# A change to a kernel

A Trainium2 kernel in Tile for eight cores. Each change is traced through the code before it is run; then its result is given, and at the end why.

## The inputs

From the reference program:

~~~python
D_MODEL = 1024
BATCH = 1
SEQ = 512
DEPTH = 2
CHUNK = 64
N_MIXERS = 2
POOL_WINDOWS = (2, 4, 8, 16)
POOL_GROUPS = len(POOL_WINDOWS)
POOL_GW = D_MODEL // POOL_GROUPS
N_HEADS = 16
HEAD_DIM = D_MODEL // N_HEADS
LEFT_CHUNKS = 8
BAND_CHUNKS = LEFT_CHUNKS + 1
BAND = BAND_CHUNKS * CHUNK
REL_CLIP = 256
D_FF = 2816
CONV_W = 3
N_A = (DEPTH + 1) // 2
N_B = DEPTH // 2
EPS = 1e-6
kernel_name = "hybrid_pool_chunkattn_convffn"
_drawn_inputs = setup_float32
def setup_float32(seed: int = 0) -> dict:
    key = jax.random.key(0)
    ks = jax.random.split(key, 16)
    f32 = jnp.float32
    D, F = D_MODEL, D_FF
    nrm = lambda k, shape, s: jax.random.normal(k, shape, f32) * s
    return {
        "x": nrm(ks[0], (BATCH, SEQ, D), 1.0),
        "mix_norm": 1.0 + nrm(ks[1], (DEPTH, D), 0.02),
        "ffn_norm": 1.0 + nrm(ks[2], (DEPTH, D), 0.02),
        "pool_w": nrm(ks[3], (N_A, POOL_GROUPS, POOL_GW, POOL_GW), POOL_GW ** -0.5),
        "pool_b": nrm(ks[4], (N_A, D), 0.02),
        "pool_scale": 1.0 + nrm(ks[5], (N_A, D), 0.1),
        "attn_wqkv": nrm(ks[6], (N_B, D, 3 * D), D ** -0.5),
        "attn_q_norm": 1.0 + nrm(ks[7], (N_B, HEAD_DIM), 0.02),
        "attn_k_norm": 1.0 + nrm(ks[8], (N_B, HEAD_DIM), 0.02),
        "attn_rel_bias": nrm(ks[9], (N_B, N_HEADS, 2 * REL_CLIP + 1), 0.1),
        "attn_wo": nrm(ks[10], (N_B, D, D), D ** -0.5),
        "ffn_w_gate": nrm(ks[11], (DEPTH, D, F), D ** -0.5),
        "ffn_w_val": nrm(ks[12], (DEPTH, D, F), D ** -0.5),
        "ffn_conv_w": nrm(ks[13], (DEPTH, CONV_W, F), CONV_W ** -0.5),
        "ffn_conv_b": nrm(ks[14], (DEPTH, F), 0.02),
        "ffn_w_out": nrm(ks[15], (DEPTH, F, D), F ** -0.5),
    }
def setup_float32(seed=0):
    import zlib
    import numpy as np
    out = dict(_drawn_inputs(seed))
    spreads = {}
    factors = {'mix_norm': 3.529,
     'ffn_norm': 3.197,
     'pool_b': 2.811,
     'attn_q_norm': 8.0,
     'attn_k_norm': 8.0,
     'attn_rel_bias': 6.862,
     'ffn_conv_b': 4.829}
    for name, (base, spread) in spreads.items():
        noise = np.random.default_rng([zlib.crc32(name.encode()), seed]).standard_normal(out[name].shape)
        drawn = base * np.exp(spread * noise) if base else spread * noise
        out[name] = __import__('jax').numpy.asarray(drawn.astype(out[name].dtype))
    for name, factor in factors.items():
        out[name] = (out[name] * factor).astype(out[name].dtype)
    return out
def setup_inputs():
    return {k: jnp.asarray(v).astype(jnp.bfloat16) for k, v in setup_float32(0).items()}
~~~

## The kernel

This version passes the check below. Lines that stand in the diff are not repeated here, as marked.

~~~python
import ml_dtypes
import numpy as np
import concourse.bass as bass
from concourse import mybir
# ... lines 5 to 10 stand in the diff
G = [list(range(8))]
NB, TB, TS, HALO = 2, 256, 32, 16
W = HALO + TS
EPS = 1e-6
FT = [(0, 128), (128, 128), (256, 96)]
NCH = 4
def input_shard_spec():
    c = ("core_a", "core_b", "hbm")
    return {
        "attn_rel_bias": (None, c, None),
        "ffn_w_gate": (None, None, c),
        "ffn_w_val": (None, None, c),
        "ffn_conv_w": (None, None, c),
        "ffn_conv_b": (None, c),
# ... lines 25 to 44 stand in the diff
    with (
# ... lines 46 to 52 stand in the diff
    ):
        _body(tc, nc, ins, out, sb, tmp, car, pg, py, pz, dr)
# ... lines 55 to 95 stand in the diff
    V.memset(ones[:], 1.0)
    pw = T([128, 4, 2, 256], BF, "pw")
    SP.dma_start(out=pw[:], in_=ins["pool_w"][0].rearrange("g (c p) d -> p g c d", p=128))
    wg, wv, wo = [], [], []
    for l in range(2):
        wg.append(T([128, 8, 352], BF, f"wg{l}"))
        wv.append(T([128, 8, 352], BF, f"wv{l}"))
        wo.append(T([128, 3, 1024], BF, f"wo{l}"))
    def load_ffn(l):
        SP.dma_start(out=wg[l][:], in_=ins["ffn_w_gate"][l].rearrange("(k p) f -> p k f", p=128))
        SP.dma_start(out=wv[l][:], in_=ins["ffn_w_val"][l].rearrange("(k p) f -> p k f", p=128))
        SP.dma_start(out=wo[l][:, 0:2, :], in_=ins["ffn_w_out"][l, 0:256, :].rearrange("(k p) d -> p k d", p=128))
# ... lines 108 to 163 stand in the diff
        def rstd_from(ps, shape, n, name, T=T):
            ln = T(shape, F32, name + "_ln")
            S.activation(ln[:], ps, ACT.Ln, bias=eps[0:shape[0], :], scale=1.0 / n)
# ... lines 167 to 173 stand in the diff
            V.tensor_mul(xg[:], xr, g.unsqueeze(2).to_broadcast([128, 8, TS]))
# ... lines 175 to 228 stand in the diff
                for c in range(2):
# ... lines 230 to 236 stand in the diff
        x1 = []
        for b in range(NB):
# ... lines 239 to 307 stand in the diff
            qf = qk[:].rearrange("p i r t -> p i (r t)")
            sq = T3([128, 2, TB], BF, f"qsq{b}")
            S.activation(sq[:], qf, ACT.Square)
            ss = py.tile([128, 2, TB], F32, name="qss", tag="py")
            PE.matmul(ss[:].rearrange("p i t -> p (i t)"), blk, sq[:].rearrange("p i t -> p (i t)"), start=True, stop=True)
            r = rstd_from(ss[:], [128, 2, TB], 64, f"qr{b}", T3)
            qn = T3([128, TB], HF, f"qn{b}")
            stt(qn[:], qf[:, 0, :], gq[:], r[:, 0, :], ALU.mult, ALU.mult)
            for h in range(2):
                hs = slice(h * 64, h * 64 + 64)
                stt(kpad[h][hs, b * TB:(b + 1) * TB], qf[hs, 1, :], gk[hs, :], r[hs, 1, :], ALU.mult, ALU.mult)
            vt = pg.tile([128, 8, TS], F32, name="vt", tag="pg")
            for k in range(8):
                PE.matmul(vt[:], wqkv[:, k, 2, :], hsrc[:, :, k, :], start=(k == 0), stop=(k == 7))
            vs = T([128, TB], HF, f"vs{b}")
# ... lines 323 to 329 stand in the diff
            po = pz.tile([128, TB], F32, name="po", tag="pz")
            for h in range(2):
                pr = T3([128, 2, nk * 128], HF, f"p{b}_{h}")
                dg = T3([128, 2, 128], HF, f"dg{b}_{h}")
# ... lines 334 to 340 stand in the diff
                    V.reduce_max(mx[:], sc[:, 0:n], axis=AX.X, negate=True)
                    sm = T([128, 1], F32, f"sm{b}_{h}_{t}")
# ... lines 343 to 349 stand in the diff
                    last = kk + 2 == nk
                    for j in range(2):
                        for t in range(2):
                            if last and j == 1 and t == 0:
                                continue
                            PE.matmul(pp_[:, j, t * 128:(t + 1) * 128], pr[:, t, (kk + j) * 128:(kk + j + 1) * 128], dg[:, t, :], start=True, stop=True)
                    if last:
                        V.tensor_copy(pt[:, kk, :], pp_[:, 0, :])
                        S.copy(pt[:, kk + 1, 128:256], pp_[:, 1, 128:256])
                    else:
                        S.copy(pt[:, kk:kk + 2, :], pp_[:])
                for kk in range(nk):
                    q0 = 128 if kk == nk - 1 else 0
                    PE.matmul(
                        po[:, q0:TB], vpad[h][:, kk, :], pt[:, kk, q0:TB],
                        start=(h == 0 and kk == 0), stop=(h == 1 and kk == nk - 1),
# ... lines 366 to 372 stand in the diff
                for r in range(8):
                    PE.matmul(pa[:, d, :], wat[:, r, d * 128:(d + 1) * 128], orecv[b][:, r, :], start=(r == 0), stop=(r == 7))
# ... lines 375 to 412 stand in the diff
~~~

## The check

Each version is built for the chip and then run in the instruction-level simulator with its race detector on. The run must end, and the outputs must be finite and agree with the reference within bounds. A version can fail by a data race, a semaphore race, a deadlock, NaN or inf, wrong values, a read of memory that it has not written, or a refusal by the build. The simulator fills memory that was never written with NaN and refuses most reads of bytes that still belong to an earlier tile. Tile gives a tile its slot at its first write; tiles of one tag take their slots in the order in which the code first writes them, while other ready work may be reordered; a deadlock over slots is found when the kernel is built. The race detector takes semaphore waits and drains, with what follows from them, as order. Queue order serves between TensorE's matmuls and transposes, except in the row-tile case below; on another engine it does not order a compute instruction's write after an earlier compute instruction's read, whatever the distance. It also counts as data races, when nothing orders them, two engines on one PSUM bank and 32-partition quadrant, reads included; two matmuls from different row tiles of one tiling mode into one bank and quadrant; and two Pool instructions in which different Q7 cores both read or both write the same 16 partitions, the cores being counted from each operand's start partition. A wait on an engine's compute instruction covers its earlier compute instructions. Most reads of SBUF or PSUM bytes last written under another tensor's name are refused, padding included.

## Change 1, to the kernel above

~~~diff
--- before.py
+++ after.py
@@ -5,6 +5,7 @@
 BF = mybir.dt.bfloat16
 HF = mybir.dt.float16
 F32 = mybir.dt.float32
+I32 = mybir.dt.int32
 ACT = mybir.ActivationFunctionType
 ALU = mybir.AluOpType
 AX = mybir.AxisListType
@@ -25,20 +26,26 @@
         "ffn_w_out": (None, c, None),
     }
 def _tables():
-    inv = np.zeros((8, NB, 4, TS), np.float32)
-    msk = np.ones((8, NB * W), np.float32)
+    win = np.zeros((8, NB * W, 4, NB * TS), np.float32)
     for r in range(8):
         for b in range(NB):
             for g, w in enumerate((2, 4, 8, 16)):
                 for j in range(TS):
-                    inv[r, b, g, j] = 1.0 / min(b * TB + r * TS + j + 1, w)
-    msk[0, :HALO] = 0.0
+                    t = b * TB + r * TS + j
+                    n = min(t + 1, w)
+                    for i in range(n):
+                        win[r, b * W + HALO + j - i, g, b * TS + j] += 1.0 / n
+                    win[r, b * W + HALO + j, g, b * TS + j] -= 1.0
     eye = np.eye(128, dtype=np.float32)
     blk = np.zeros((128, 128), np.float32)
     blk[:64, :64] = 1.0
     blk[64:, 64:] = 1.0
-    const = np.concatenate([eye, eye[::-1], blk], axis=1).astype(ml_dtypes.bfloat16)
-    return inv.reshape(8, -1), msk, const
+    sel = np.zeros((128, NB * TS), np.float32)
+    for b in range(NB):
+        for j in range(TS):
+            sel[b * W + HALO + j, b * TS + j] = 1.0
+    const = np.concatenate([sel, eye, eye[::-1], blk], axis=1).astype(np.float16)
+    return win.reshape(8, NB * W, -1).astype(np.float16), const
 def kernel(tc, ins, outs):
     nc = tc.nc
     out = outs[0]
@@ -46,7 +53,7 @@
         tc.sbuf_pool(name="sb", bufs=1) as sb,
         tc.sbuf_pool(name="tmp", bufs=3) as tmp,
         tc.sbuf_pool(name="car", bufs=6) as car,
-        tc.psum_pool(name="pg", bufs=3) as pg,
+        tc.psum_pool(name="pg", bufs=6) as pg,
         tc.psum_pool(name="py", bufs=3) as py,
         tc.psum_pool(name="pz", bufs=2) as pz,
         tc.tile_pool(name="dr", bufs=1, space=bass.MemoryType.DRAM) as dr,
@@ -55,41 +62,38 @@
 def _body(tc, nc, ins, out, sb, tmp, car, pg, py, pz, dr):
     PE, V, S, P, SP = nc.tensor, nc.vector, nc.scalar, nc.gpsimd, nc.sync
     stt = V.scalar_tensor_tensor
-    pid = nc.partition_id()
-    inv_np, msk_np, const_np = _tables()
-    inv_d = nc.inline_tensor(inv_np, name="t_inv")
-    msk_d = nc.inline_tensor(msk_np, name="t_msk")
+    T = lambda shape, dt, name: sb.tile(shape, dt, name=name)
+    pid = SP.partition_id()
+    win_np, const_np = _tables()
+    win_d = nc.inline_tensor(win_np, name="t_win")
     const_d = nc.inline_tensor(const_np, name="t_const")
-    T = lambda shape, dt, name: sb.tile(shape, dt, name=name)
+    cst = T([128, 448], HF, "cst")
+    S.dma_start(out=cst[:], in_=const_d[:, :])
+    sel, idh, anti, blk = cst[0:NB * W, 0:64], cst[:, 64:192], cst[:, 192:320], cst[:, 320:448]
     x = ins["x"]
     xt = T([NB * W, 1024], BF, "xt")
+    SP.dma_start(out=xt[W:2 * W, :], in_=x[0, bass.ds(pid * TS + (TB - HALO), W), :])
     SP.dma_start(out=xt[HALO:W, :], in_=x[0, bass.ds(pid * TS, TS), :])
-    SP.dma_start(out=xt[W:2 * W, :], in_=x[0, bass.ds(pid * TS + (TB - HALO), W), :])
     SP.dma_start(out=xt[0:HALO, :], in_=x[0, bass.ds(((pid + 15) % 16) * TS + HALO, HALO), :])
-    cst = T([128, 384], BF, "cst")
-    S.dma_start(out=cst[:], in_=const_d[:, :])
-    ident, anti, blk = cst[:, 0:128], cst[:, 128:256], cst[:, 256:384]
-    idh = T([128, 128], HF, "idh")
-    V.tensor_copy(idh[:], ident)
+    win = T([NB * W, 4, NB * TS], HF, "win")
+    SP.dma_start(out=win[:].rearrange("p g t -> p (g t)"), in_=win_d[bass.ds(pid, 1), :, :].rearrange("o p c -> (o p) c"))
     prm = T([50, 128], BF, "prm")
     S.dma_start(out=prm[0:16, :], in_=ins["mix_norm"].rearrange("l (k p) -> (l k) p", p=128))
-    S.dma_start(out=prm[16:32, :], in_=ins["ffn_norm"].rearrange("l (k p) -> (l k) p", p=128))
+    S.preload_act_table_set("natural_log_exp_and_others")
     S.dma_start(out=prm[32:40, :], in_=ins["pool_b"].rearrange("l (k p) -> (l k) p", p=128))
     S.dma_start(out=prm[40:48, :], in_=ins["pool_scale"].rearrange("l (k p) -> (l k) p", p=128))
+    P.dma_start(out=prm[16:32, :], in_=ins["ffn_norm"].rearrange("l (k p) -> (l k) p", p=128))
     for i, n in enumerate(("attn_q_norm", "attn_k_norm")):
-        for h in range(2):
-            S.dma_start(out=prm[48 + i:49 + i, h * 64:h * 64 + 64], in_=ins[n][:, :])
+        src = ins[n][:, :]
+        P.dma_start(
+            out=prm[48 + i:49 + i, :].rearrange("o (h d) -> o h d", h=2),
+            in_=src.unsqueeze(1).to_broadcast([1, 2, 64]),
+        )
     cwr = T([8, 352], BF, "cwr")
-    S.dma_start(out=cwr[0:6, :], in_=ins["ffn_conv_w"].rearrange("l j f -> (l j) f"))
-    S.dma_start(out=cwr[6:8, :], in_=ins["ffn_conv_b"][:, :])
-    msk = T([NB * W, 1], F32, "msk")
-    S.dma_start(out=msk[:], in_=msk_d[bass.ds(pid, 1), :].rearrange("o p -> p o"))
-    inv = T([128, NB, 4, TS], F32, "inv")
-    S.dma_start(
-        out=inv[:].rearrange("p b g t -> p (b g t)"),
-        in_=inv_d[bass.ds(pid, 1), :].to_broadcast([128, NB * 4 * TS]),
-    )
-    S.preload_act_table_set("natural_log_exp_and_others")
+    P.dma_start(out=cwr[0:6, :], in_=ins["ffn_conv_w"].rearrange("l j f -> (l j) f"))
+    P.dma_start(out=cwr[6:8, :], in_=ins["ffn_conv_b"][:, :])
+    tab = T([2, 513], BF, "tab")
+    P.dma_start(out=tab[:], in_=ins["attn_rel_bias"][0, :, :])
     eps = T([128, 1], F32, "eps")
     V.memset(eps[:], EPS)
     ones = T([128, 128], BF, "ones")
@@ -108,56 +112,44 @@
         SP.dma_start(out=wo[l][0:96, 2, :], in_=ins["ffn_w_out"][l, 256:352, :])
     load_ffn(0)
     wqkv = T([128, 8, 3, 128], BF, "wqkv")
-    for i in range(3):
-        SP.dma_start(
-            out=wqkv[:, :, i, :],
-            in_=ins["attn_wqkv"][0, :, bass.ds(pid * 128 + i * 1024, 128)].rearrange("(k p) c -> p k c", p=128),
-        )
     wat = T([128, 8, 1024], BF, "wat")
-    SP.dma_start(out=wat[:], in_=ins["attn_wo"][0].rearrange("(r p) d -> p r d", p=128))
-    load_ffn(1)
-    pp = pz.tile([128, 50], BF, name="pp", tag="pz")
-    PE.transpose(pp[:], prm[:], ident[0:50, 0:50])
+    def load_attn(gate):
+        P.tensor_copy(wqkv[0:1, 0, :, 0:1].rearrange("p i c -> p (i c)"), gate)
+        P.tensor_copy(wat[0:1, 0, 0:1], gate[:, 0:1])
+        for i in range(3):
+            SP.dma_start(
+                out=wqkv[:, :, i, :],
+                in_=ins["attn_wqkv"][0, :, bass.ds(pid * 128 + i * 1024, 128)].rearrange("(k p) c -> p k c", p=128),
+            )
+        SP.dma_start(out=wat[:], in_=ins["attn_wo"][0].rearrange("(r p) d -> p r d", p=128))
+    def gated_ffn1(gate):
+        for t in (wg[1], wv[1], wo[1]):
+            P.tensor_copy(t[0:1, 0:3, 0:1].rearrange("p i c -> p (i c)"), gate)
+        load_ffn(1)
+    pp = pz.tile([128, 50], F32, name="pp", tag="pz")
+    PE.matmul(pp[:], prm[:], idh[0:50, 0:50], start=True, stop=True)
     prT = T([128, 50], F32, "prT")
     V.tensor_copy(prT[:], pp[:])
-    cT = T([128, 3, 8], F32, "cT")
-    for ft, (f0, fn) in enumerate(FT):
-        pc = pz.tile([128, 8], BF, name="pc", tag="pz")
-        PE.transpose(pc[0:fn, :], cwr[:, f0:f0 + fn], ident[0:8, 0:8])
-        V.tensor_copy(cT[0:fn, ft, :], pc[0:fn, :])
     g_mix = [prT[:, 0:8], prT[:, 8:16]]
     g_ffn = [prT[:, 16:24], prT[:, 24:32]]
     p_b, p_s = prT[:, 32:40], prT[:, 40:48]
     gk = prT[:, 49:50]
-    gq = T([128, 1], F32, "gq")
-    V.tensor_scalar_mul(gq[:], prT[:, 48:49], 0.125)
-    tab = T([2, 513], BF, "tab")
-    S.dma_start(out=tab[:], in_=ins["attn_rel_bias"][0, :, :])
-    rv = T([2, 640], BF, "rv")
-    V.tensor_copy(rv[:, 0:255], tab[:, 512:513].to_broadcast([2, 255]))
-    V.tensor_copy(rv[:, 255:639], tab[:, 129:513][:, ::-1])
-    V.memset(rv[:, 639:640], 0.0)
-    rvd = dr.tile([2, 640], BF, name="rvd")
-    S.dma_start(out=rvd[:], in_=rv[:])
-    bias = T([128, 2, 512], BF, "bias")
-    for h in range(2):
-        src = rvd[h:h + 1, 0:512]
-        S.dma_start(out=bias[:, h, :], in_=bass.AP(src.tensor, src.offset, [[1, 128], [1, 512]]))
-    V.memset(bias[64:128, :, 448:512], -1e30)
     hall = [[T([128, 8, 8, TS], HF, f"hall{s}_{b}") for b in range(NB)] for s in range(3)]
-    recv = [[T([128, NCH, 8, 2 * TS], HF, f"recv{l}_{b}") for b in range(NB)] for l in range(2)]
+    recv0 = [T([128, NCH, 8, 2 * TS], HF, f"recv0_{b}") for b in range(NB)]
+    recv1 = [T([128, 2, 8, 128], HF, f"recv1_{b}") for b in range(NB)]
+    xrecv = [T([128, 8, TS], HF, f"xrecv{b}") for b in range(NB)]
     orecv = [T([128, 8, TS], HF, f"orecv{b}") for b in range(NB)]
-    gath = [dr.tile([TB, 1024], BF, name=f"gath{b}") for b in range(NB)]
-    kpad = [T([128, 512], BF, f"kpHF{h}") for h in range(2)]
-    vpad = [T([128, 4, 128], BF, f"vpHF{h}") for h in range(2)]
+    gath = [T([128, 2, 8, 128], BF, f"gath{b}") for b in range(NB)]
+    kpad = [T([128, 512], HF, f"kp{h}") for h in range(2)]
+    vpad = [T([128, 4, 128], HF, f"vp{h}") for h in range(2)]
     for h in range(2):
         P.memset(kpad[h][:], 0.0)
         P.memset(vpad[h][:], 0.0)
-    shared = [t[:] for s in hall for t in s] + [t[:] for l in recv for t in l] + [t[:] for t in orecv] + [t[:] for t in gath]
-    nsem = 3 * NB + 2 * NB * NCH + NB + NB
+    shared = [t[:] for s in hall for t in s] + [t[:] for l in (recv0, recv1, xrecv, orecv, gath) for t in l]
+    nsem = 3 * NB + NB * NCH + 2 * NB + NB + NB + 2 * NB
     with tc.collective(replica_groups=G, shared_outs=shared, sems=nsem) as cc:
         sems = list(cc.sems)
-        def xchg(dst, src, kind, pat, tile):
+        def xchg(dst, src, kind, pat):
             s = sems.pop(0)
             inc = cc.remote_dma_broadcast_einops(dst, src, remote_sem=s, **{kind: pat})
             cc.wait_inc(s, inc, acquire=[dst])
@@ -167,7 +159,18 @@
             r = T(shape, F32, name + "_r")
             S.activation(r[:], ln[:], ACT.Exp, scale=-0.5)
             return r
-        def norm_send(xr, g, dst, name):
+        def rstd_newton(ps, shape, n, name):
+            v = T(shape, F32, name + "_v")
+            V.tensor_scalar(v[:], ps, 1.0 / n, EPS, ALU.mult, ALU.add)
+            y = T(shape, F32, name + "_y")
+            V.tensor_scalar(y[:].bitcast(I32), v[:].bitcast(I32), -0.5, float(0x5F3759DF), ALU.mult, ALU.add)
+            s = T(shape, F32, name + "_s")
+            for _ in range(2):
+                V.tensor_mul(s[:], v[:], y[:])
+                stt(s[:], s[:], -0.5, y[:], ALU.mult, ALU.mult)
+                stt(y[:], s[:], 1.5, y[:], ALU.add, ALU.mult)
+            return y
+        def norm_send(xr, g, dst, name, newton=False):
             sq = tmp.tile([128, 8, TS], BF, name="nsq", tag="nsq")
             S.activation(sq[:], xr, ACT.Square)
             xg = tmp.tile([128, 8, TS], F32, name="nxg", tag="nxg")
@@ -175,54 +178,37 @@
             ss = pz.tile([128, TS], F32, name="ss", tag="pz")
             for k in range(8):
                 PE.matmul(ss[:], ones[:], sq[:, k, :], start=(k == 0), stop=(k == 7))
-            r = rstd_from(ss[:], [128, TS], 1024, name)
+            r = (rstd_newton if newton else rstd_from)(ss[:], [128, TS], 1024, name)
             hb = T([128, 8, TS], HF, name + "_h")
             V.tensor_mul(hb[:], xg[:], r[:].unsqueeze(1).to_broadcast([128, 8, TS]))
-            xchg(dst[:], hb[:], "repeat", "R p k t -> S p R k t", None)
+            xchg(dst[:], hb[:], "repeat", "R p k t -> S p R k t")
+            return hb
         st_cm = tc.sbuf_pool(name="st", bufs=1)
         st = st_cm.__enter__()
         T2 = lambda shape, dt, name: st.tile(shape, dt, name=name)
         sqx = T2([NB * W, 1024], BF, "sqx")
-        ssx = T2([NB * W, 1], F32, "ssx")
-        S.activation(sqx[:], xt[:], ACT.Square, accum_out=ssx[:])
-        rx = rstd_from(ssx[:], [NB * W, 1], 1024, "rx")
-        rm = T2([NB * W, 1], F32, "rm")
-        V.tensor_mul(rm[:], rx[:], msk[:])
+        ssx = T2([NB * W, 2], F32, "ssx")
+        S.activation(sqx[:, 0:512], xt[:, 0:512], ACT.Square, accum_out=ssx[:, 0:1])
+        stt(sqx[:, 512:], xt[:, 512:], 1.0, xt[:, 512:], ALU.mult, ALU.mult, accum_out=ssx[:, 1:2])
+        sst = T2([NB * W, 1], F32, "sst")
+        V.tensor_add(sst[:], ssx[:, 0:1], ssx[:, 1:2])
+        rx = rstd_from(sst[:], [NB * W, 1], 1024, "rx")
         hx = T2([NB * W, 1024], HF, "hx")
-        V.tensor_scalar_mul(hx[:], xt[:], rm[:])
-        px = py.tile([128, 8, NB * W], BF, name="px", tag="py")
+        V.tensor_scalar_mul(hx[:, 0:512], xt[:, 0:512], rx[:])
+        S.mul(hx[:, 512:], xt[:, 512:], rx[:])
+        px = py.tile([128, 8, NB * TS], F32, name="px", tag="py")
         for k in range(8):
-            PE.transpose(px[:, k, :], xt[:, k * 128:(k + 1) * 128], ident[0:NB * W, 0:NB * W])
-        ph = py.tile([128, 8, NB * W], HF, name="ph", tag="py")
-        for k in range(8):
-            PE.transpose(ph[:, k, :], hx[:, k * 128:(k + 1) * 128], idh[0:NB * W, 0:NB * W])
-        xpb = T2([128, 8, NB, TS], F32, "xpb")
+            PE.matmul(px[:, k, :], xt[:, k * 128:(k + 1) * 128], sel, start=True, stop=True)
         pbs = T2([128, 8], F32, "pbs")
         V.tensor_mul(pbs[:], p_b, p_s)
-        for b in range(NB):
-            V.tensor_add(
-                xpb[:, :, b, :],
-                px[:, :, b * W + HALO:(b + 1) * W],
-                pbs[:].unsqueeze(2).to_broadcast([128, 8, TS]),
-            )
-        hT = T2([128, 8, NB, W], F32, "hT")
-        V.tensor_mul(
-            hT[:].rearrange("p k b w -> p k (b w)"),
-            ph[:],
-            g_mix[0].unsqueeze(2).to_broadcast([128, 8, NB * W]),
-        )
-        cur, sh = hT, 1
-        yb = T2([128, 8, NB, TS], HF, "yb")
-        for g in range(4):
-            k0 = 2 * g
-            nxt = T2([128, 8 - k0, NB, W], F32, f"win{g}")
-            lo = 2 * sh - 1
-            V.tensor_add(nxt[:, :, :, lo:], cur[:, cur.shape[1] - (8 - k0):, :, lo:], cur[:, cur.shape[1] - (8 - k0):, :, lo - sh:W - sh])
-            m = tmp.tile([128, 2, NB, TS], F32, name="wm", tag="wm")
-            for b in range(NB):
-                V.tensor_mul(m[:, :, b, :], nxt[:, 0:2, b, HALO:], inv[:, b, g, :].unsqueeze(1).to_broadcast([128, 2, TS]))
-            V.tensor_sub(yb[:, k0:k0 + 2], m[:], hT[:, k0:k0 + 2, :, HALO:])
-            cur, sh = nxt, sh * 2
+        xpb = T2([128, 8, NB * TS], F32, "xpb")
+        V.tensor_add(xpb[:], px[:], pbs[:].unsqueeze(2).to_broadcast([128, 8, NB * TS]))
+        ph = py.tile([128, 8, NB * TS], F32, name="ph", tag="py")
+        for k in range(8):
+            PE.matmul(ph[:, k, :], hx[:, k * 128:(k + 1) * 128], win[:, k // 2, :], start=True, stop=True)
+        yb = T2([128, 8, NB * TS], HF, "yb")
+        for k0 in (0, 4):
+            V.tensor_mul(yb[:, k0:k0 + 4], ph[:, k0:k0 + 4], g_mix[0][:, k0:k0 + 4].unsqueeze(2).to_broadcast([128, 4, NB * TS]))
         pm = pz.tile([128, 8, NB * TS], F32, name="pm", tag="pz")
         for g in range(4):
             for d in range(2):
@@ -230,7 +216,7 @@
                     PE.matmul(
                         pm[:, 2 * g + d, :],
                         pw[:, g, c, d * 128:(d + 1) * 128],
-                        yb[:, 2 * g + c].rearrange("p b t -> p (b t)"),
+                        yb[:, 2 * g + c],
                         start=(c == 0),
                         stop=(c == 1),
                     )
@@ -239,69 +225,108 @@
             tm = T2([128, 8, TS], F32, f"x1m{b}")
             V.tensor_mul(tm[:], pm[:, :, b * TS:(b + 1) * TS], p_s.unsqueeze(2).to_broadcast([128, 8, TS]))
             xb = T([128, 8, TS], F32, f"x1_{b}")
-            V.tensor_add(xb[:], tm[:], xpb[:, :, b, :])
+            V.tensor_add(xb[:], tm[:], xpb[:, :, b * TS:(b + 1) * TS])
             x1.append(xb)
-            norm_send(xb[:], g_ffn[0], hall[0][b], f"n0_{b}")
+            hb = norm_send(xb[:], g_ffn[0], hall[0][b], f"n0_{b}")
+        load_attn(hb[0:1, 0, 0:3])
         st_cm.__exit__(None, None, None)
+        cT = T([128, 3, 8], F32, "cT")
+        for ft, (f0, fn) in enumerate(FT):
+            pc = pz.tile([128, 8], F32, name="pc", tag="pz")
+            PE.matmul(pc[0:fn, :], cwr[:, f0:f0 + fn], idh[0:8, 0:8], start=True, stop=True)
+            V.tensor_copy(cT[0:fn, ft, :], pc[0:fn, :])
+        gq = T([128, 1], F32, "gq")
+        V.tensor_scalar_mul(gq[:], prT[:, 48:49], 0.125)
+        rv = T([2, 640], BF, "rv")
+        P.tensor_copy(rv[:, 0:255], tab[:, 512:513].to_broadcast([2, 255]))
+        P.tensor_copy(rv[:, 255:639], tab[:, 129:513][:, ::-1])
+        P.memset(rv[:, 639:640], 0.0)
+        rvd = dr.tile([2, 640], BF, name="rvd")
+        S.dma_start(out=rvd[:], in_=rv[:])
+        bias = T([128, 2, 512], BF, "bias")
+        src = rvd[0:2, 0:512]
+        S.dma_start(out=bias[:, :, 0:448], in_=bass.AP(src.tensor, src.offset, [[1, 128], [640, 2], [1, 448]]))
+        src = rvd[0:2, 448:512]
+        S.dma_start(out=bias[0:64, :, 448:512], in_=bass.AP(src.tensor, src.offset, [[1, 64], [640, 2], [1, 64]]))
+        P.memset(bias[64:128, :, 448:512], -1e30)
         late_cm = tc.sbuf_pool(name="late", bufs=1)
         late = late_cm.__enter__()
         T3 = lambda shape, dt, name: late.tile(shape, dt, name=name)
-        carry = {}
-        def ffn_up(l, b, hsrc):
+        acc = [[T([128, 2 + NB * TB], HF, f"a{l}_{ft}") for ft in range(3)] for l in range(2)]
+        for l in range(2):
+            for ft in range(3):
+                P.memset(acc[l][ft][:, 0:2], 0.0)
+        def gates(l, b, hsrc):
+            cs = []
+            for ft, (f0, fn) in enumerate(FT):
+                gp = pg.tile([128, 8, TS], F32, name="gp", tag="pg")
+                for k in range(8):
+                    PE.matmul(gp[0:fn], wg[l][:, k, f0:f0 + fn], hsrc[:, :, k, :], start=(k == 0), stop=(k == 7))
+                a = acc[l][ft][0:fn, b * TB:]
+                S.copy(a[:, 2:TB + 2], gp[0:fn].rearrange("p r t -> p (r t)"))
+                w = lambda j: cT[0:fn, ft, j:j + 1]
+                c = car.tile([128, TB], F32, name="c", tag="c")
+                V.tensor_scalar(c[0:fn], a[:, 2:TB + 2], w(3 * l + 2), w(6 + l), ALU.mult, ALU.add)
+                stt(c[0:fn], a[:, 1:TB + 1], w(3 * l + 1), c[0:fn], ALU.mult, ALU.add)
+                stt(c[0:fn], a[:, 0:TB], w(3 * l), c[0:fn], ALU.mult, ALU.add)
+                S.activation(c[0:fn], c[0:fn], ACT.Silu)
+                cs.append(c)
+            return cs
+        def vals(l, b, hsrc, cs):
             us = []
             for ft, (f0, fn) in enumerate(FT):
-                gv = pg.tile([128, 2, 8, TS], F32, name="gv", tag="pg")
-                for i, w in enumerate((wg[l], wv[l])):
-                    for k in range(8):
-                        PE.matmul(gv[0:fn, i], w[:, k, f0:f0 + fn], hsrc[:, :, k, :], start=(k == 0), stop=(k == 7))
-                ga = gv[0:fn, 0].rearrange("p r t -> p (r t)")
-                va = gv[0:fn, 1].rearrange("p r t -> p (r t)")
-                a = car.tile([128, TB + 2], F32, name="a", tag="a")
-                if b == 0:
-                    P.memset(a[:, 0:2], 0.0)
-                else:
-                    P.tensor_copy(a[0:fn, 0:2], carry[l, ft][0:fn, TB:TB + 2])
-                carry[l, ft] = a
-                S.copy(a[0:fn, 2:], ga)
-                c = tmp.tile([128, TB], F32, name="c", tag="c")
-                S.activation(c[0:fn], ga, ACT.Identity, bias=cT[0:fn, ft, 6 + l:7 + l], scale=cT[0:fn, ft, 3 * l + 2:3 * l + 3])
-                stt(c[0:fn], a[0:fn, 1:TB + 1], cT[0:fn, ft, 3 * l + 1:3 * l + 2], c[0:fn], ALU.mult, ALU.add)
-                stt(c[0:fn], a[0:fn, 0:TB], cT[0:fn, ft, 3 * l:3 * l + 1], c[0:fn], ALU.mult, ALU.add)
-                e = tmp.tile([128, TB], F32, name="e", tag="e")
-                S.activation(e[0:fn], c[0:fn], ACT.Exp, scale=-1.0)
-                cv = tmp.tile([128, TB], F32, name="cv", tag="cv")
-                V.tensor_mul(cv[0:fn], c[0:fn], va)
+                vp = pg.tile([128, 8, TS], F32, name="vp", tag="pg")
+                for k in range(8):
+                    PE.matmul(vp[0:fn], wv[l][:, k, f0:f0 + fn], hsrc[:, :, k, :], start=(k == 0), stop=(k == 7))
                 u = car.tile([128, TB], HF, name="u", tag="u")
-                d = tmp.tile([128, TB], F32, name="d", tag="d")
-                V.tensor_scalar_add(d[0:fn], e[0:fn], 1.0)
-                V.reciprocal(d[0:fn], d[0:fn])
-                V.tensor_mul(u[0:fn], cv[0:fn], d[0:fn])
+                V.tensor_mul(u[0:fn], cs[ft][0:fn], vp[0:fn].rearrange("p r t -> p (r t)"))
                 us.append(u)
             return us
-        def ffn_down(l, b, us):
-            send = (T if l == 0 else T3)([128, NCH, 8, 2 * TS], HF, f"send{l}_{b}")
+        def down0(b, us):
+            send = T([128, NCH, 8, 2 * TS], HF, f"send0_{b}")
             for c in range(NCH):
                 yo = py.tile([128, 2, TB], F32, name="yo", tag="py")
                 for i in range(2):
                     d = 2 * c + i
                     for ft, (f0, fn) in enumerate(FT):
-                        PE.matmul(yo[:, i, :], wo[l][0:fn, ft, d * 128:(d + 1) * 128], us[ft][0:fn, :], start=(ft == 0), stop=(ft == 2))
+                        PE.matmul(yo[:, i, :], wo[0][0:fn, ft, d * 128:(d + 1) * 128], us[ft][0:fn, :], start=(ft == 0), stop=(ft == 2))
                 eng = V.tensor_copy if c % 2 == 0 else S.copy
                 eng(
                     send[:, c].rearrange("p s (k t) -> p k s t", k=2),
                     yo[:].rearrange("p k (s t) -> p k s t", s=8),
                 )
-                xchg(recv[l][b][:, c], send[:, c], "rearrange", "R p S f -> S p R f", None)
+                xchg(recv0[b][:, c], send[:, c], "rearrange", "R p S f -> S p R f")
+        def down1(b, us):
+            send = T3([128, 2, 8, 128], HF, f"send1_{b}")
+            for t in range(2):
+                for hf in range(2):
+                    yo = py.tile([128, 512], F32, name="yo1", tag="py")
+                    for ft, (f0, fn) in enumerate(FT):
+                        PE.matmul(yo[:], us[ft][0:fn, t * 128:(t + 1) * 128], wo[1][0:fn, ft, hf * 512:(hf + 1) * 512], start=(ft == 0), stop=(ft == 2))
+                    eng = V.tensor_copy if hf == 0 else S.copy
+                    eng(send[:, t, 4 * hf:4 * hf + 4, :].rearrange("p s d -> p (s d)"), yo[:])
+                xchg(recv1[b][:, t], send[:, t], "rearrange", "R p S f -> S p R f")
+        def finish_block(b):
+            fin = T([128, 2, 128], BF, f"fin{b}")
+            for t in range(2):
+                fo = pz.tile([128, 128], F32, name="fo", tag="pz")
+                PE.matmul(fo[:], xrecv[b][:, 4 * t:4 * t + 4, :].rearrange("p r t -> p (r t)"), idh, start=True, stop=False)
+                for r in range(8):
+                    PE.matmul(fo[:], idh, recv1[b][:, t, r, :], start=False, stop=(r == 7))
+                V.tensor_copy(fin[:, t, :], fo[:])
+                xchg(gath[b][:, t], fin[:, t], "repeat", "R p f -> S p R f")
+                t0 = b * TB + t * 128
+                SP.dma_start(out=out[0, t0:t0 + 128, :], in_=gath[b][:, t].rearrange("p r f -> p (r f)"))
         def reduce_add(l, b, xr, name):
             red = pz.tile([128, 8, TS], F32, name="red", tag="pz")
             for c in range(NCH):
                 for r in range(8):
-                    PE.matmul(red[:, 2 * c:2 * c + 2, :].rearrange("p k t -> p (k t)"), ident, recv[l][b][:, c, r, :], start=(r == 0), stop=(r == 7))
+                    PE.matmul(red[:, 2 * c:2 * c + 2, :].rearrange("p k t -> p (k t)"), idh, recv0[b][:, c, r, :], start=(r == 0), stop=(r == 7))
             xn = T([128, 8, TS], F32, name)
             V.tensor_add(xn[:], red[:], xr)
             return xn
         def attn(b, hsrc):
-            qk = pg.tile([128, 2, 8, TS], F32, name="qk", tag="pg")
+            qk = py.tile([128, 2, 8, TS], F32, name="qk", tag="py")
             for i in range(2):
                 for k in range(8):
                     PE.matmul(qk[:, i], wqkv[:, k, i, :], hsrc[:, :, k, :], start=(k == 0), stop=(k == 7))
@@ -323,7 +348,7 @@
             S.copy(vs[:], vt[:].rearrange("p r t -> p (r t)"))
             vv = pz.tile([128, 2, 128], HF, name="vv", tag="pz")
             for t in range(2):
-                PE.transpose(vv[:, t, :], vs[:, t * 128:(t + 1) * 128], idh[:])
+                PE.transpose(vv[:, t, :], vs[:, t * 128:(t + 1) * 128], idh)
             for h in range(2):
                 V.tensor_copy(vpad[h][:, 2 * b:2 * b + 2, h * 64:h * 64 + 64], vv[:, :, h * 64:h * 64 + 64])
             nk = 2 * b + 2
@@ -334,7 +359,7 @@
                 for t in range(2):
                     i = 2 * b + t
                     n = (i + 1) * 128
-                    sc = pg.tile([128, 512], F32, name="sc", tag="pg")
+                    sc = py.tile([128, 512], F32, name="sc", tag="py")
                     PE.matmul(sc[:, 0:n], anti, bias[:, h, 512 - n:512], start=True, stop=False)
                     PE.matmul(sc[:, 0:n], qn[:, t * 128:(t + 1) * 128], kpad[h][:, 0:n], start=False, stop=True)
                     mx = T([128, 1], F32, f"mx{b}_{h}_{t}")
@@ -343,7 +368,7 @@
                     S.activation(pr[:, t, 0:n], sc[:, 0:n], ACT.Exp, bias=mx[:], accum_out=sm[:])
                     rc = T([128, 1], F32, f"rc{b}_{h}_{t}")
                     V.reciprocal(rc[:], sm[:])
-                    V.tensor_scalar_mul(dg[:, t, :], ident, rc[:])
+                    V.tensor_scalar_mul(dg[:, t, :], idh, rc[:])
                 pt = T3([128, nk, 256], HF, f"pt{b}_{h}")
                 for kk in range(0, nk, 2):
                     pp_ = py.tile([128, 2, 256], F32, name="ptp", tag="py")
@@ -366,7 +391,7 @@
                     )
             ob = T([128, 8, TS], HF, f"ob{b}")
             V.tensor_copy(ob[:].rearrange("p s t -> p (s t)"), po[:])
-            xchg(orecv[b][:], ob[:], "rearrange", "R p S f -> S p R f", None)
+            xchg(orecv[b][:], ob[:], "rearrange", "R p S f -> S p R f")
         def attn_out(b, xr, name):
             pa = pz.tile([128, 8, TS], F32, name="pa", tag="pz")
             for d in range(8):
@@ -375,38 +400,35 @@
             xn = T([128, 8, TS], F32, name)
             V.tensor_add(xn[:], pa[:], xr)
             return xn
-        for b in range(NB):
-            us = ffn_up(0, b, hall[0][b])
-            ffn_down(0, b, us)
-        x2 = []
-        for b in range(NB):
-            xn = reduce_add(0, b, x1[b][:], f"x2_{b}")
-            x2.append(xn)
-            norm_send(xn[:], g_mix[1], hall[1][b], f"n1_{b}")
-        for b in range(NB):
-            attn(b, hall[1][b])
-        x3 = []
-        for b in range(NB):
+        h0, h1, h2 = hall
+        cA = gates(0, 0, h0[0])
+        uA = vals(0, 0, h0[0], cA)
+        cB = gates(0, 1, h0[1])
+        down0(0, uA)
+        uB = vals(0, 1, h0[1], cB)
+        x2 = [None, None]
+        x2[0] = reduce_add(0, 0, x1[0][:], "x2_0")
+        norm_send(x2[0][:], g_mix[1], h1[0], "n1_0")
+        down0(1, uB)
+        x2[1] = reduce_add(0, 1, x1[1][:], "x2_1")
+        hb = norm_send(x2[1][:], g_mix[1], h1[1], "n1_1")
+        gated_ffn1(hb[0:1, 0, 0:3])
+        def out_norm(b, newton):
             xn = attn_out(b, x2[b][:], f"x3_{b}")
+            norm_send(xn[:], g_ffn[1], h2[b], f"n2_{b}", newton)
             x3b = T([128, 8, TS], HF, f"x3b{b}")
             P.tensor_copy(x3b[:], xn[:])
-            x3.append(x3b)
-            norm_send(xn[:], g_ffn[1], hall[2][b], f"n2_{b}")
-        for b in range(NB):
-            us = ffn_up(1, b, hall[2][b])
-            ffn_down(1, b, us)
-        for b in range(NB):
-            fin = T([TS, 1024], BF, f"fin{b}")
-            for hf in range(2):
-                fo = py.tile([TS, 512], F32, name="fo", tag="py")
-                for d in range(4):
-                    dd = 4 * hf + d
-                    c, i = dd // 2, dd % 2
-                    o = fo[:, d * 128:(d + 1) * 128]
-                    PE.matmul(o, x3[b][:, dd, :], ident, start=True, stop=False)
-                    for r in range(8):
-                        PE.matmul(o, recv[1][b][:, c, r, i * TS:(i + 1) * TS], ident, start=False, stop=(r == 7))
-                V.tensor_copy(fin[:, hf * 512:(hf + 1) * 512], fo[:])
-            xchg(gath[b][:], fin[:], "repeat", "R p f -> S (R p) f", None)
-            SP.dma_start(out=out[0, b * TB:(b + 1) * TB, :], in_=gath[b][:])
+            xchg(xrecv[b][:], x3b[:], "rearrange", "R p S f -> S p R f")
+        attn(0, h1[0])
+        out_norm(0, False)
+        attn(1, h1[1])
+        cA = gates(1, 0, h2[0])
+        uA = vals(1, 0, h2[0], cA)
+        out_norm(1, True)
+        cB = gates(1, 1, h2[1])
+        down1(0, uA)
+        uB = vals(1, 1, h2[1], cB)
+        finish_block(0)
+        down1(1, uB)
+        finish_block(1)
         late_cm.__exit__(None, None, None)
~~~

### Trace

1. The diff in order.
- `I32` is added.
- `_tables`: `win` [8, 96, 4, 64] replaces `inv` and `msk`. `const` becomes fp16 with 448 columns: `sel`, `eye`, flipped eye, `blk`.
- Pools: `pg` goes from bufs=3 to bufs=6; `py` stays at 3 and `pz` at 2.
- Loads: `cst`, `win`, `prm`, `cwr` and `tab` are loaded, some now on the Pool queue. `pid` comes from `SP.partition_id()`.
- `load_attn` and `gated_ffn1`: small Pool copies into the weight tiles precede their DMAs.
- `pp`, `pc`, `px` and `ph` become fp32 matmuls. `recv1`, `xrecv` and `gath` get new shapes, `gath` now in SBUF. `nsem` is rewritten.
- `rstd_newton` is added; the pool mixer becomes a matmul by `win`.
- `gates`/`vals` replace `ffn_up`, with tiles `gp` and `vp` of tag `pg`. `down0`, `down1` and `finish_block` replace `ffn_down` and the tail.
- `attn`: `qk` and `sc` move from tag `pg` to `py`.
- The order of the main sequence changes.

2. Does `win` reproduce the windows? For r=0, b=0, w=16, j=0: t=0, n=1, so only row 16 gets 1.0, then -1.0, giving 0. The old mean minus itself is also 0. For j=31: n=16, rows 47 down to 32 get 1/16 and row 47 loses 1. For r=7, b=1, j=31: rows 48+16+31=95 down to 80, the last row of `xt`. Halo rows of core 0, block 0 have weight 0, so `msk` is no longer needed. Their data is finite: `((0+15)%16)*32+16` = 496 loads 16 real rows. Closed.

3. Constants: 64+128+128+128 = 448, matching `cst` [128, 448]. `sel` is `cst[0:96, 0:64]`, with row b*48+16+j mapped to column b*32+j. `px` then holds the 64 tokens per block of 128 features: 8*64*4 = 2048 bytes, one bank. `ph` has the same size and reads `win[:, k // 2, :]`, two k per group. Closed.

4. Are the semaphores counted right? `nsem` = 6+8+4+2+2+4 = 26. Uses: `norm_send` 3*2 = 6; `down0` 4*2 = 8; `down1` 2*2 = 4; `orecv` 2; `xrecv` 2; `gath` 2*2 = 4. The sum is 26, so no pop from an empty list.

5. Does `rstd_newton` converge? The integer view of v is scaled by -0.5 and added to 0x5F3759DF, in fp32 inside VectorE; rounding at about 1.6e9 costs some 64 units of the bit pattern, a relative error near 1e-5 in y. Each trip takes s = v*y, then -0.5*s*y, then (s+1.5)*y, the usual step. Two trips bring the error to about 5e-6. Values are sound.

6. Gates: `P.tensor_copy(wqkv[0:1, 0, :, 0:1]...)` writes three elements from `hb[0:1, 0, 0:3]`, both in SBUF, legal for Pool. The DMAs after it overwrite these bytes as a write after write on the same tile, which Tile orders. `wat` gets one element. `wo[1]` has a middle dimension of 3, so `0:3` fits. All are overwritten before the matmuls read them.

7. Relative bias: `rv` is 255+384+1 = 640 columns. The first DMA reaches 127+447 = 574; the second starts at 448 and reaches 448+63+63 = 574. Row step 640 selects the head. Both stay inside `rvd`. `bias[64:128, :, 448:512]` is written by the memset, the remainder by the two DMAs, so nothing is unwritten.

8. `gates`: `acc` has 2+512 columns. Block 0 views from 0, writes 2:258; block 1 views from 256, writes 258:514 and reads its two carry columns 256 and 257 from block 0. The first two columns are zeroed by the memset. `car` bufs=6 with tags `c` and `u`: at most `cA` and `cB` are live, 3+3 = 6 tiles. That fits exactly.

9. `finish_block`: `fo` [128, 128] starts with `xrecv` as the stationary operand and `idh`, giving tokens by features; then `idh` with `recv1[b][:, t, r, :]` adds eight partial sums. Sender r's `fin` goes to slot R of `gath`; features line up as r*128. Each output row slice is written once per core. Orientation is consistent.

10. PSUM space. Before the diff: `pg` 3, `py` 3, `pz` 2 slots. `gv` is 2*8*32*4 = 2048 bytes, and `yo` and `pm` also 2048, so 8 slots of one bank fill all 8 banks, 16 KiB per partition, exactly.

After it: `pg` holds `gp`, `vp` and `vt`, each 8*32*4 = 1024 bytes, with `qk` and `sc` (2048) moved to `py`. The question is whether six slots of 1024 bytes fit in the three remaining banks: 6*1024 = 6144 = 3 banks unpadded, and the total would be exactly 16384. The move of `qk` and `sc` fits that aim.

But Tile pads a PSUM tile to whole banks, and two live tiles never share a bank. Each `pg` slot therefore takes 2048 bytes: 6*2048 + 3*2048 + 2*2048 = 22528 bytes, 11 banks, against the 16384 bytes and 8 banks the Trainium skill's PSUM page gives. The three pools are open together in one `with`, so their ranges cannot overlap. All three tags are used by unconditional code.

11. If slots were packed in half banks instead: `gp` for ft=1 would start a group with `start=True` beside ft=0's finished data, while ScalarE reads ft=0 in the same bank and quadrants. The skill's PSUM page gives that as a collision even at disjoint columns, unless bank dependencies serialise it; bits cleared by the start would leave finished data intact. That path is possible only if padding is absent.

12. Weighing: the arithmetic, the counts and the written bytes hold up. The PSUM demand of 11 banks against 8 is met at slot allocation, on any schedule, before any run. The forecast is a refusal by the build for lack of PSUM space; the remaining doubt is whether half-bank slots are packed, in which case the version could pass.

Verdict before the run: the build refuses it (chance of passing: 27 in 100).

### Result

The version was refused by the build.

~~~text
ValueError: Not enough space for pool "py" with 6 kb per partition, max_allocated=0 in MemoryType.PSUM. There was 2 banks left
Pool allocated at kernel.py:64
~~~

## Trying a fix

Step 10 found it. The message's 2 banks left are the 8 banks less the six padded slots of `pg`; its 6 kb is `py`, three slots of one bank. With `pz` the demand is 11, so three slots must go, and only the change's `bufs=6` added any.

~~~diff
--- before.py
+++ after.py
@@ -54,5 +54,5 @@
         tc.sbuf_pool(name="tmp", bufs=3) as tmp,
         tc.sbuf_pool(name="car", bufs=6) as car,
-        tc.psum_pool(name="pg", bufs=6) as pg,
+        tc.psum_pool(name="pg", bufs=3) as pg,
         tc.psum_pool(name="py", bufs=3) as py,
         tc.psum_pool(name="pz", bufs=2) as pz,
~~~

Three pools of 3, 3 and 2 banks take exactly 8. Each `gp`, `vp` and `vt` is freed by one copy or multiply that needs no later `pg` tile, so three slots should not deadlock; `qk` with `qss` needs two of `py`. The risk is a second fault that the refusal hid, in the Pool gates, the `Silu` call or the rewritten exchanges; the traced counts speak against it. Chance of passing: 75 in 100.

The patched version passed the check.

The pass confirms that 3 + 3 + 2 = 8 banks fit and that three `pg` slots cause no deadlock; the patched version was not run on a chip. The patch cures the fault by taking back the three extra slots for `gp`, `vp` and `vt`; a fourth `pg` tile must therefore wait until an earlier one gives up its slot. The other two PSUM pools need no mending. No second fault showed.

## Why change 1 failed

Two rules decide the case. Tile pads a PSUM tile to whole banks, so halving the bytes of a tile that already fits in one bank frees no room; and pools open together need separate ranges, whose sum must stay within the 8 banks per partition that the Trainium skill's PSUM page gives. Before the change the three `bufs` values summed to exactly 8, with no bank to spare for another slot.

On a chip. The build refuses this version, so no program exists and nothing reaches a chip.

The trace in hindsight. The forecast was right, and step 10 decided it; its totals recount correctly.

Step 1 is false in a detail: "`recv1`, `xrecv` and `gath` get new shapes". `xrecv` is a new buffer with no earlier shape.

The result settles the doubt kept in steps 11 and 12, "whether half-bank slots are packed": six `pg` slots used six banks. Step 11's hazard is therefore moot in this kernel. The sums 448 in step 3, 26 in step 4 and 574 in step 7 also recount, and the patched version, which keeps those lines, passed.

To carry over. When a change raises `bufs` on a PSUM pool, even one whose tiles became smaller, count slots in whole 2 KiB banks, not tile bytes, and add up every pool open at the same time against 8 banks.
